# A change to a kernel

A Trainium2 kernel in Tile. Each change is traced through the code before it is run; then its result is given, and at the end why.

## The inputs

From the reference program:

~~~python
D_MODEL = 1024
BATCH = 1
SEQ = 2048
DEPTH = 2
N_META = 16
BLOCK = 128
N_PAD = BLOCK - N_META
NORM_EPS = 1e-6
NEG = -1e30
SB_HEADS = 8
SB_DIM = 64
SB_WIDTH = SB_HEADS * SB_DIM
MLA_HEADS = 8
MLA_Q_LORA = 256
MLA_KV_LORA = 128
MLA_NOPE = 64
MLA_ROPE = 32
MLA_V = 64
MLA_WIDTH = MLA_HEADS * MLA_V
ROPE_BASE = 10000.0
SWA_HEADS = 16
SWA_KV_HEADS = 2
SWA_DIM = 64
SWA_WINDOW = 128
SWA_WIDTH = SWA_HEADS * SWA_DIM
EVEN_SPLITS = [SB_WIDTH, SB_WIDTH, SB_WIDTH, SB_WIDTH,
               MLA_Q_LORA, MLA_KV_LORA, MLA_ROPE, MLA_WIDTH]
EVEN_IN = sum(EVEN_SPLITS)
EVEN_OUT = SB_WIDTH + MLA_WIDTH
ODD_SPLITS = [SWA_WIDTH, SWA_KV_HEADS * SWA_DIM, SWA_KV_HEADS * SWA_DIM, SWA_WIDTH]
ODD_IN = sum(ODD_SPLITS)
ODD_OUT = SWA_WIDTH
kernel_name = "hybrid_stickbreak_mla_swa_meta"
_drawn_inputs = setup_inputs
def setup_inputs(seed: int = 0) -> dict:
    key = jax.random.key(seed)
    ks = jax.random.split(key, 13)
    ne = (DEPTH + 1) // 2
    no = DEPTH // 2
    f32 = jnp.float32
    def w(k, shape, fan_in):
        return jax.random.normal(k, shape, f32) * (fan_in ** -0.5)
    def gain(k, shape):
        return 1.0 + 0.05 * jax.random.normal(k, shape, f32)
    return {
        "x": jax.random.normal(ks[0], (BATCH, SEQ, D_MODEL), f32),
        "meta": jax.random.normal(ks[1], (N_META, D_MODEL), f32),
        "norm_g": gain(ks[2], (DEPTH, D_MODEL)),
        "final_g": gain(ks[3], (D_MODEL,)),
        "ev_w_in": w(ks[4], (ne, D_MODEL, EVEN_IN), D_MODEL),
        "ev_q_norm_g": gain(ks[5], (ne, MLA_Q_LORA)),
        "ev_kv_norm_g": gain(ks[6], (ne, MLA_KV_LORA)),
        "ev_w_uq": w(ks[7], (ne, MLA_Q_LORA, MLA_HEADS * (MLA_NOPE + MLA_ROPE)), MLA_Q_LORA),
        "ev_w_ukv": w(ks[8], (ne, MLA_KV_LORA, MLA_HEADS * (MLA_NOPE + MLA_V)), MLA_KV_LORA),
        "ev_w_out": w(ks[9], (ne, EVEN_OUT, D_MODEL), EVEN_OUT),
        "od_w_in": w(ks[10], (no, D_MODEL, ODD_IN), D_MODEL),
        "od_sinks": 0.5 * jax.random.normal(ks[11], (no, SWA_HEADS), f32),
        "od_w_out": w(ks[12], (no, ODD_OUT, D_MODEL), ODD_OUT),
    }
def setup_inputs(seed=0):
    import zlib
    import numpy as np
    out = dict(_drawn_inputs(seed))
    spreads = {}
    factors = {'meta': 2.861, 'ev_q_norm_g': 8.0, 'ev_kv_norm_g': 8.0, 'od_sinks': 11.127}
    for name, (base, spread) in spreads.items():
        noise = np.random.default_rng([zlib.crc32(name.encode()), seed]).standard_normal(out[name].shape)
        drawn = base * np.exp(spread * noise) if base else spread * noise
        out[name] = __import__('jax').numpy.asarray(drawn.astype(out[name].dtype))
    for name, factor in factors.items():
        out[name] = (out[name] * factor).astype(out[name].dtype)
    return out
~~~

## The kernel

This version passes the check below. Parts that the changes do not touch are left out, as marked.

~~~python
import heapq
from contextlib import ExitStack
import numpy as np
import concourse.bass as bass
import concourse.tile as tile
from concourse import mybir
F32 = mybir.dt.float32
F32R = mybir.dt.float32r
AF = mybir.ActivationFunctionType
ALU = mybir.AluOpType
AX = mybir.AxisListType
PSUM = bass.MemoryType.PSUM
# ... lines 13 to 18 left out
PAD = 10
BK = 122
BC = BK + 1
NB = 17
NT = BK * NB
assert PAD + NMETA + SEQ == NT
# ... lines 25 to 27 left out
EV = [512, 512, 512, 512, 256, 128, 32, 512]
EO = [0] + list(np.cumsum(EV))
OH, OD_ = 16, 64
QB = 108
NQB = 19
WIN = 252
EPS = 1e-6
NEG = -1e30
CW = 32.0
MOFF = 384.0
QG = [(0, 1), (1, 5), (5, 9), (9, 13), (13, 17)]
DG = [(0, 4), (4, 8), (8, 11), (11, 14), (14, 17)]
GW = 4 * BK
def constants():
    f = np.float32
    c = {}
# ... lines 44 to 55 stand in the diff
    te[1:BC, 1:] = -(i[:, None] >= i[None, :]).astype(f)
    c["tri"] = te
    ms = np.zeros((P, BK), f)
    ms[1:BC] = np.where(i[:, None] < i[None, :], 0, NEG)
    c["ms"] = ms
    c["mk"], c["mk0"] = mk, mk0
    names = list(c)
    pack = np.concatenate([c[n] for n in names], axis=1)
    off, o = {}, 0
    for n in names:
        off[n] = (o, o + c[n].shape[1])
        o += c[n].shape[1]
    crow = np.zeros((5, 4, NT), f)
    crow[0, 0::2] = 1
    crow[1, 0::2] = -MOFF
    crow[1, 0::2, :PAD] = -2.0 ** 99
    crow[4, 0::2] = 1
    half = ROPE // 2
    inv = np.power(f(10000.0), -np.arange(half, dtype=f) / f(half)).astype(f)
    pos = np.maximum(np.arange(NT) - PAD, 0).astype(f)
    ang = pos[None, :] * inv[:, None]
    cos, sin = (x.astype(f) for x in (np.cos(ang), np.sin(ang)))
    ropek = np.concatenate([cos, cos, -sin, sin], 0)
    ropeq = np.tile(np.stack([cos, sin], 1), (MH, 1, 1))
    slopes = np.power(f(2.0), f(-8.0) * (np.arange(OH, dtype=f) + f(1)) / f(OH)).astype(f)
    bias = np.zeros((3, QB, WIN), f)
    q = np.arange(QB)[:, None]
    w = np.arange(WIN)[None, :]
    srel = w - NMETA - 128
    d = (q - srel).astype(f)
    for v, lo in enumerate((0, -QB, -100000)):
        ok = (d >= 0) & (d < 128) & (srel >= lo) & (w >= NMETA)
        bias[v] = np.where(ok, -d, NEG)
        bias[v, :, :NMETA] = -(q + NMETA - np.arange(NMETA)[None, :]).astype(f)
    slo = np.zeros((P, 8 + 2 * OH), f)
# ... lines 91 to 94 left out
    return dict(crow=crow, pack=pack, off=off, ropek=ropek, ropeq=ropeq, bias=bias, slo=slo, slopes=slopes)
# ... lines 96 to 106 left out
def attention_plan():
    ops = []
    def buf(ring):
        b = Buf()
        b.ring, b.users = ring, 0
        return b
    def op(kind, s, m, eng, cost, deps, acq=(), rel=(), alt=None, late=()):
        o = Op()
        o.kind, o.s, o.m, o.eng, o.cost, o.alt = kind, s, m, eng, cost, alt
        o.deps = [(d, HEAD.get((d.kind, kind), 0)) for d in deps if d is not None] + [(d, DMA_NS) for d in late]
        o.acq, o.rel, o.outs = acq, [], []
        for b in rel:
            use(o, b)
        ops.append(o)
        return o
    def use(o, b):
# ... lines 123 to 131 stand in the diff
        return n / 1.2 + 85
    def gps(n):
        return n * 2.1 + 190
    groups = [(p, g) for p in range(NPAIR) for g in (4, 3, 2, 1, 0)]
    qk_s = qk_m = None
    q_ends, done, gdone, i = [], {}, [], 0
    for gi, (p, g) in enumerate(groups):
        G = Group()
        G.p, G.g, G.i = p, g, gi
        G.b0, G.b1 = QG[g]
        G.n = (G.b1 - G.b0) * BK
        G.acc = [None, None]
# ... lines 144 to 150 stand in the diff
            s.first, s.last = t == 0, t == G.b1 - 1
            s.bs, s.bm = G.b1 - 1 - t, t
            s.js, s.jm = max(s.bs - G.b0, 0) * BK, max(s.bm - G.b0, 0) * BK
            s.ns, s.nm = G.n - s.js, G.n - s.jm
            s.zp, s.sp, s.h, s.l, s.a, s.ms, s.pt = ([None, None] for _ in range(7))
            late_s, late_m = ([x] if s.first and x else [] for x in gate)
            if p and g == 4:
                for late, b in ((late_s, s.bs), (late_m, s.bm)):
                    late += next(done[p - 1, x] for x in RELOAD if group_of(b) in RELOAD[x])
# ... lines 160 to 167 stand in the diff
                o = op("lo", s, m, "Pool", gps(s.ns), [o], [b_l], [b_sp], alt=("DVE", 2.2 * dve(s.ns)))
                o = tri[m] = op("tri", s, m, "PE", pe(2, s.ns), [o], rel=[b_h, b_l])
# ... lines 170 to 184 stand in the diff
                    acc[m], b_acc[m] = x, b_p
                else:
                    o = op("acc", s, m, "Pool", gps(s.nm), [x, acc[m]], rel=[b_p], alt=("DVE", 2.2 * dve(s.nm)))
                    acc[m] = o
                    if t == 1:
# ... lines 190 to 200 stand in the diff
                done[p, g].append(op("rm", s, 0, "Pool", gps(G.n), [o, og], rel=[b_og, b_rd]))
                gdone.append(done[p, g])
            prev = s
            i += 1
        q_ends.append((qk_s, qk_m))
    for o in ops:
        for d, w in o.deps:
            d.outs.append((o, w))
    return ops
# ... lines 210 to 218 stand in the diff
       ("Pool", "ACT"): 80}
def list_schedule(ops, rank=RANK, move=MOVE, rings=RINGS):
    engines = ("PE", "ACT", "DVE", "Pool")
    held = {r: [] for r in rings}
    users, wait, rt, pri = {}, {}, {}, {}
    ready = {e: [] for e in engines}
    for i, o in enumerate(ops):
        wait[o], rt[o] = len(o.deps), 0
        pri[o] = (o.s.i + rank[o.kind] + rank["head"] * o.m, i)
        for b in o.rel:
            users[b] = b.users
        if not o.deps:
            ready[o.eng].append(o)
    busy = {e: 0 for e in engines}
    out, events, tick, now = [], [], 0, 0
    while len(out) < len(ops):
        again = True
        while again:
            again = False
            for e in engines:
# ... lines 239 to 241 left out
                for src in engines:
                    for o in ready[src]:
                        own = src == e
                        if rt[o] > now or not own and (not o.alt or o.alt[0] != e or busy[src] - now < move[o.kind]):
# ... lines 246 to 248 left out
                        k = (pri[o][0] + (0 if own else rank["other"]), pri[o][1])
                        if best is None or k < best[0]:
                            best = (k, o, src)
                if best:
                    _, o, src = best
                    ready[src].remove(o)
# ... lines 255 to 257 left out
                    busy[e] = now + (o.cost if src == e else o.alt[1])
# ... lines 259 to 264 left out
        while True:
            now, _, what, x = heapq.heappop(events)
# ... lines 267 to 284 left out
def build(tc, a, off, upto=99):
    nc = tc.nc
    V, S, G, T = nc.vector, nc.scalar, nc.gpsimd, nc.tensor
# ... lines 288 to 300 left out
    def pool(st, name, bufs, space=None, right=False):
        kw = dict(reuse_waits="tile") if space != DRAM else {}
# ... lines 303 to 313 left out
    d_sk = [dt_(f"d_sk{p}", [64, 4, NB * BC], F32R) for p in range(NPAIR)]
# ... lines 315 to 317 left out
    d_v = dt_("d_v", [BC, NB, 512])
    d_mv = dt_("d_mv", [BK, NB, 512])
    d_sg = [dt_(f"d_sg{p}", [P, NT]) for p in range(8)]
    d_og = [dt_(f"d_og{g}", [P, 8, (b1 - b0) * BK]) for g, (b0, b1) in enumerate(QG)]
# ... lines 322 to 329 left out
    ident = cst.tile([P, P], F32, name="ident")
# ... lines 331 to 339 left out
    def split(hi, lo, src, heng=None, leng=None):
        (heng or V).tensor_copy(hi, src)
        (leng or G).tensor_tensor(lo, src, f(hi), op=ALU.subtract)
# ... lines 343 to 345 left out
    def dense(ps, wh, wl, xh, xl, c0, c1, m0, m1, hook=None):
        k_n = wh.shape[1]
        o = ps[:m1 - m0, :c1 - c0]
        for k in range(k_n):
            T.matmul(o, wh[:, k, m0:m1], xh[:, k, c0:c1], start=(k == 0), stop=False)
            T.matmul(o, wh[:, k, m0:m1], xl[:, k, c0:c1], start=False, stop=False)
            T.matmul(o, wl[:, k, m0:m1], xh[:, k, c0:c1], start=False, stop=(k == k_n - 1))
# ... lines 353 to 355 left out
    def dense_tm(ps, xh, xl, r0, r1, wh, wl, c0, c1):
        k_n = wh.shape[1]
        o = ps[:r1 - r0, :c1 - c0]
        for k in range(k_n):
            T.matmul(o, xh[:, k, r0:r1], wh[:, k, c0:c1], start=(k == 0), stop=False)
            T.matmul(o, xh[:, k, r0:r1], wl[:, k, c0:c1], start=False, stop=False)
            T.matmul(o, xl[:, k, r0:r1], wh[:, k, c0:c1], start=False, stop=(k == k_n - 1))
        return o
    def silu(pool_, ps, n):
        g = pool_.tile([P, 512], F32, tag="sl", name="sl", bufs=2)[:, :n]
        V.tensor_scalar(g, ps, -1.0, 88.0, op0=ALU.mult, op1=ALU.min)
# ... lines 367 to 369 left out
        V.tensor_tensor(g, ps, g, op=ALU.mult)
        return g
    def load_w(wp, rp, src, c0, n, g, segs=None, eng=None):
        raw = rp.tile([P, KT, P], F32, tag="raw", name="raw")[:, :, :n]
        for (s0, s1, o0) in (segs or [(c0, c0 + n, 0)]):
            dma(raw[:, :, o0:o0 + s1 - s0], src[:, s0:s1].rearrange("(k p) c -> p k c", p=P))
        if g is not None:
            (eng or G).tensor_tensor(raw, raw, g.unsqueeze(2).to_broadcast([P, KT, n]), op=ALU.mult)
        wh = wp.tile([P, KT, P], F32R, tag="wh", name="wh")[:, :, :n]
        wl = wp.tile([P, KT, P], F32R, tag="wl", name="wl")[:, :, :n]
        split(wh, wl, raw)
        return wh, wl
    b2 = ExitStack()
    MSC = float((NOPE + ROPE) ** -0.5)
    plan = list_schedule(attention_plan())
    groups = sorted({o.s.G.i: o.s.G for o in plan}.values(), key=lambda g: g.i)
    slots = dict(big=0, small=0)
    KS = {}
    p0, p1 = off["tri"][0], off["mk0"][1]
    def open_b2():
        nonlocal qps, kp0, cp, rnd
        qps = [pool(b2, "qp0", 1), None]
        cp_ = pool(b2, "cp", 1)
# ... lines 393 to 400 stand in the diff
            alloc_k(0, g, "early")
        load_qs(groups[0])
        load_k(0, 4, mla=False)
        load_qm(groups[0])
        load_k(0, 0, sb=False)
        load_mk(0, 1)
    qps = kp0 = kps = cp = None
    rnd = {}
    def C(n):
        return cp[:, off[n][0] - p0:off[n][1] - p0]
    def early(p, g, x):
        return p == 0 and (x in (0, 2) if g == 4 else x in (1, 3) if g == 0 else x == 1 and g == 1)
    def alloc_k(p, g, when="all"):
        nb = QG[g][1] - QG[g][0]
        w, size = ("small", 2) if g == 0 else ("big", 5)
# ... lines 416 to 419 left out
        for x, (t, sh, dt) in enumerate((("k", [P, 4, nb * BC], F32R), ("mk", [98, 4, nb * BK], F32R),
# ... lines 421 to 425 left out
    def load_mk(p, g):
        c0, c1 = QG[g][0] * BK, QG[g][1] * BK
        mk = KS[p, g][2]
        for m in range(2):
            dma(mk[0:64, 2 * m:2 * m + 2], d_mk[:, NPAIR * m + p, :, c0:c1])
        dma(mk[64:98], d_kr[:, :, c0:c1])
    def load_mv(p, g):
        dma(KS[p, g][4][:BK], d_mv[:, QG[g][0]:QG[g][1], p * P:(p + 1) * P])
    def load_k(p, g, sb=True, mla=True):
        c0, c1 = QG[g][0] * BK, QG[g][1] * BK
        _, k, mk, v, mv = KS[p, g]
        if sb:
            for j in range(2):
                dma(k[64 * j:64 * j + 64], d_sk[p][:, :, QG[g][0] * BC:QG[g][1] * BC])
# ... lines 440 to 442 left out
        if sb:
            dma(v[:BC], d_v[:, QG[g][0]:QG[g][1], p * P:(p + 1) * P])
    def load_qs(G):
        c0, n = G.b0 * BK, G.n
        G.q = qps[G.i % 2].tile([P, 2, GW], F32R, tag="q", name="q")
        dma(G.q[:, :, :n], d_sq[G.p][:, :, c0:c0 + n])
    def load_qm(G):
        c0, n = G.b0 * BK, G.n
        G.mq = qps[G.i % 2].tile([98, 4, GW], F32R, tag="mq", name="mq")
# ... lines 452 to 455 left out
    with ExitStack() as st:
# ... lines 457 to 461 left out
        ust.enter_context(tc.manual_schedule(engines={E_.PE, E_.Activation, E_.DVE, E_.Pool, E_.SP}))
# ... lines 463 to 473 left out
        with ExitStack() as st2:
# ... lines 475 to 481 left out
            def load_x0(b):
                xt = xts[b] = tmp.tile([P, D], F32, tag="xt", name="xt", bufs=3)
                if b == 0:
                    V.memset(xt[0:32], 0.0)
                    dma(xt[32:BK], a["x"][0, 32 - PAD - NMETA:BK - PAD - NMETA])
                    dma(xt[PAD + NMETA:32], a["x"][0, 0:32 - PAD - NMETA])
                    dma(xt[PAD:PAD + NMETA], a["meta"])
                else:
                    r = b * BK - PAD - NMETA
                    dma(xt[:BK], a["x"][0, r:r + BK])
            def scale0(b):
# ... lines 493 to 497 left out
                V.tensor_scalar(xt[:BK], xt[:BK], sq[:BK], None, op0=ALU.mult)
            def trans0(b):
                tps[b] = [ps_t.tile([P, 512], F32, tag="nt", name="nt") for _ in range(2)]
                xt = xts.pop(b)
                for k in range(KT):
                    T.transpose(tps[b][k // 4][:, (k % 4) * BK:(k % 4 + 1) * BK], xt[:BK, k * P:(k + 1) * P],
                                ident[:BK, :BK])
            def evac0(b):
                tp, c = tps.pop(b), slice(b * BK, (b + 1) * BK)
                for j in range(2):
# ... lines 508 to 512 left out
                    for i, k in enumerate(k4):
                        V.scalar_tensor_tensor(xl[:, k, c], o[i], g[i], f(xh[:, k, c]), op0=ALU.mult, op1=ALU.subtract)
# ... lines 515 to 535 left out
            dma(ident, a["pack"][:, off["ident"][0]:off["ident"][1]])
# ... lines 537 to 540 left out
            for t, src in ((gT[1], a["norm_g"][1]), (qng, a["ev_q_norm_g"][0]), (kng, a["ev_kv_norm_g"][0])):
                dma(t, src.rearrange("(k p) -> p k", p=P))
            warm = ps_v.tile([P, 512], F32, tag="v", name="warm")
            for i in range(14):
                T.matmul(warm[:, :P], ones, ones, start=(i == 0), stop=(i == 13))
# ... lines 546 to 590 left out
        def col0(i):
            kind, p = COLS[i]
            return dict(q=EO[0], k=EO[1], g=EO[3], m=EO[7])[kind] + p * P
        def col_w(i):
            return load_w(wp, rp, win, col0(i), P, None)
        def col_unit(i, w, b0, b1, tmp, hook=None, stg=None):
            kind, p = COLS[i]
            c0, c1 = b0 * BK, b1 * BK
# ... lines 599 to 606 left out
            if kind == "k":
                u = t[:, :, :(b1 - b0) * BC].rearrange("p s (b c) -> p s b c", c=BC)
                G.memset(f(u[:, :, :, 0:1]), 0.0)
                hi, lo = (u[:, i, :, 1:] for i in range(2))
                o = o.rearrange("p (b c) -> p b c", c=BK)
            else:
                hi, lo = (t[:, i, :n] for i in range(2))
            S.activation(hi, o, AF.Copy, scale=x)
            V.scalar_tensor_tensor(lo, o, x, f(hi), op0=ALU.mult, op1=ALU.subtract)
# ... lines 616 to 619 left out
            else:
                for m in range(2):
                    dma(d_sk[p][:, 2 * m:2 * m + 2, b0 * BC:b1 * BC], t[64 * m:64 * m + 64, :, :(b1 - b0) * BC])
        with ExitStack() as st2:
# ... lines 624 to 629 left out
            def rope_evac(x1, x2, c1, c2, op, n, t, t12=(("rt1", tmp, 1), ("rt2", tmp, 1))):
                m = x1.shape[0]
                t1, t2 = (y.tile([P, 512], F32, tag=x, name=x, bufs=z)[:m, :n] for x, y, z in t12)
                V.tensor_tensor(t1, x1, c1, op=ALU.mult)
                V.tensor_tensor(t2, x2, c2, op=ALU.mult)
                V.tensor_tensor(t1, t1, t2, op=op)
                split(t[:m, 0, :n], t[:m, 1, :n], t1)
            def latent(ws, c0, n, before=None, between=None):
                nk = len(ws)
                cf, sq = [], []
                for j in range(nk):
# ... lines 641 to 648 left out
                    (V if j else G).tensor_tensor(q[:, :n], c[:, :n], c[:, :n], op=ALU.mult)
                    cf.append(c)
                    sq.append(q)
                if nk == 2:
                    V.tensor_tensor(sq[0][:, :n], sq[0][:, :n], sq[1][:, :n], op=ALU.add)
                return cf, sq[0]
            def latent_norm(cp_, cf, sq, gs, n):
                nk = len(cf)
                ss = ps_x.tile([P, 512], F32, tag="x", name="pss")
                T.matmul(ss[:, :n], ones, sq[:, :n], start=True, stop=True)
# ... lines 659 to 663 left out
                for j in range(nk):
                    V.scalar_tensor_tensor(cf[j][:, :n], cf[j][:, :n], gs[:, j:j + 1], r[:, :n],
                                           op0=ALU.mult, op1=ALU.mult)
                    split(ch[:, j, :n], cl[:, j, :n], cf[j][:, :n], leng=(V, G)[j])
                return ch, cl
            def kr_unit(w, c0, n):
                ps = ps_x.tile([P, 512], F32, tag="x", name="pskr")
                for k in range(KT):
                    both = (ps[:, :n], w[:, k], xh[:, k, c0:c0 + n])
                    high = (ps[0:64, :n], w[:, k, 0:64], xl[:, k, c0:c0 + n])
                    for i, x in enumerate((both, high) if k == 0 else (high, both)):
                        T.matmul(*x, start=(k == 0 and i == 0), stop=(k == KT - 1 and i == 1), skip_group_check=True)
                return ps
            def kr_out(ps, c0, n, tab):
# ... lines 678 to 681 left out
                V.tensor_tensor(t0[0:64, :n], ps[0:64, :n], u[0:64, :n], op=ALU.add)
                rope_evac(t0[0:32, :n], t0[32:64, :n], tab[0:32, 0, :n], tab[32:64, 0, :n], ALU.add, n, t)
                for i in range(2):
                    dma(d_kr[0:32, 2 * i:2 * i + 2, c0:c0 + n], t[:, :, :n])
            def up_nope(w, ch, cl, c0, n, dst):
                dv = dst.rearrange("r (m p) s c -> r m p s c", m=2)
                for pp in range(2):
                    t = stage(n)
                    for i in range(2):
                        p = 2 * pp + i
# ... lines 692 to 694 left out
                    for m in range(2):
                        dma(dv[0:64, m, 2 * pp:2 * pp + 2, :, c0:c0 + n].rearrange("r p s c -> r (p s) c"),
                            t[64 * m:64 * m + 64].rearrange("r p s c -> r (p s) c"))
            def kv_up(c0, n, ch, cl):
                up_nope(wk, ch, cl, c0, n, d_mk)
                b0 = c0 // BK
                nb = n // BK
                for i in range(nb):
# ... lines 703 to 709 left out
                    if i % 2 or i == nb - 1:
                        dma(d_mv[:, b0 + i - i % 2:b0 + i + 1], vt[:BK, :i % 2 + 1])
            def q_up(c0, n, ch, cl):
# ... lines 713 to 718 left out
                for t, (c1, c2, op) in enumerate(((cos, sin, ALU.subtract), (sin, cos, ALU.add))):
# ... lines 720 to 726 left out
            SEG = [(b0 * BK, (b1 - b0) * BK) for b0, b1 in DG]
# ... lines 728 to 732 left out
            prev = None
            for g, (c0, n) in enumerate(SEG):
# ... lines 735 to 746 left out
                if prev:
                    kv_up(*prev)
                prev = (c0, n) + latent_norm(kvp, *lat, kng, n)
# ... lines 750 to 752 left out
            def middle():
                wq[1] = split_w(raw_q, V)
                kv_up(*prev)
# ... lines 756 to 765 left out
            first = []
# ... lines 767 to 774 left out
            for c0, n in SEG[1:]:
                if c0 == SEG[-2][0]:
                    raw_c = raw_w([(col0(0), col0(0) + P, 0)])
                if c0 == SEG[1][0]:
                    l0, n0 = lat, SEG[0][1]
                    lat = latent(wq, c0, n, lambda: first.extend([0, n0, *latent_norm(qp, *l0, qng, n0)]))
                    prev = first
# ... lines 782 to 785 left out
                q_up(*prev)
                prev = (c0, n) + latent_norm(qp, *lat, qng, n)
            for j in range(2):
                col_unit(0, nxt, DG[j][0], DG[j][1], None, None, stage)
            q_up(*prev)
            ust.close()
        with ExitStack() as st2:
# ... lines 793 to 802 left out
            V.tensor_copy(ident_b, ident)
            low = mxp.tile([P, 1], F32, name="low", bufs=1)
            G.memset(low, 2 * NEG)
# ... lines 806 to 808 left out
            msk0 = mxp.tile([P, BK - PAD], F32, name="msk0", bufs=1)
            dma(msk0, a["pack"][:, off["mq0"][0] + PAD:off["mq0"][1]])
            def mla_max():
                row = None
                for p in range(NPAIR):
                    for m in range(2):
# ... lines 815 to 817 left out
                        G.memset(mc, 2 * NEG)
                        for g in (4, 3, 2, 1, 0):
                            b0, b1 = QG[g]
                            n = (b1 - b0) * BK
                            Q = mxp.tile([96, GW], F32R, tag="mxq", name="mxq")
                            dma(Q[:, :n], d_mq[0:96, NPAIR * m + p, 0, b0 * BK:b1 * BK])
                            for b in range(b0, b1):
                                hi_, i = (b + 1) * BK, 0
                                while hi_ > PAD:
                                    lo_ = max(PAD, hi_ - 512)
# ... lines 828 to 830 left out
                                    T.matmul(o, Q[:, (b - b0) * BK:(b - b0 + 1) * BK], K[:, lo_:hi_], start=True, stop=True)
                                    if i == 0:
                                        msk = msk0[:BK] if b == 0 else mskd[:BK, 512 - w:]
                                        V.tensor_tensor_reduce(o, o, msk, 1.0, low[:BK], op0=ALU.add,
# ... lines 835 to 845 left out
                        V.tensor_scalar(mn[:BK], mx[:BK], -1.0, None, op0=ALU.mult)
                        def row(mn=mn, h=NPAIR * m + p):
                            ps = ps_x.tile([P, 512], F32, tag="x", name="psr")
                            T.matmul(ps[:NB, :BK], mn[:BK], ident_b[:BK, :BK], start=True, stop=True)
# ... lines 850 to 863 left out
            for i in range(len(COLS)):
                cur, nxt = nxt, (col_w(i + 1) if i + 1 < len(COLS) else None)
                for j, (b0, b1) in enumerate(DG):
                    if i > 0:
                        col_unit(i, cur, b0, b1, tmp, hook)
                    elif j > 1:
                        col_unit(i, cur, b0, b1, tmp)
            assert credit[0] < -1e6
    if upto < 2:
        b2.close()
        es.close()
        return dict(d_sq=d_sq, d_sk=d_sk, d_mq=d_mq, d_mk=d_mk, d_v=d_v, d_mv=d_mv, d_sg=d_sg)
    with b2:
# ... lines 877 to 882 left out
        ps_a = pool(b2, "psa", 1, PSUM)
        def load_sg(G):
            c0, n = G.b0 * BK, G.n
            G.sg = sgp.tile([P, 2, GW], F32, tag="sg", name="sg")
            for i in range(2):
                dma(G.sg[:, i, :n], d_sg[4 * i + G.p][:, c0:c0 + n])
        def work(tag, bufs, dt=F32):
            return tp.tile([P, GW], dt, tag=tag, name=tag, bufs=bufs)
        def loc(b):
            kg = group_of(b)
            return kg, b - QG[kg][0]
        def qks(s, m):
            kg, bi = loc(s.bs)
            k = KS[s.G.p, kg][1]
            c = slice(bi * BC, (bi + 1) * BC)
# ... lines 898 to 908 stand in the diff
        def carry(s, m):
            n, k = s.ns, s.prev.ns
            V.tensor_scalar(s.sp[m][0:1, n - k:n], s.prev.zp[m][0:1, :k], -1.0 / CW, None, op0=ALU.mult)
        def high(s, m, on):
            n, sp = s.ns, s.sp[m]
            h = s.h[m] = work(f"h{m}", 2, F32R)
            if on == "ACT":
                S.activation(h[:BC, :n], sp[:BC, :n], AF.Copy)
            else:
                V.tensor_copy(h[:BC, :n], sp[:BC, :n])
        def low(s, m, on):
            n = s.ns
            l = s.l[m] = work(f"l{m}", 2, F32R)
            on_(on).tensor_tensor(l[:BC, :n], s.sp[m][:BC, :n], f(s.h[m][:BC, :n]), op=ALU.subtract)
        def tri(s, m):
            n, z = s.ns, s.zp[m]
            T.matmul(z[:BC, :n], rnd["tri"][:BC], s.h[m][:BC, :n], start=False, stop=False, skip_group_check=True)
            T.matmul(z[:BC, :n], rnd["tri"][:BC], s.l[m][:BC, :n], start=False, stop=True, skip_group_check=True)
# ... lines 927 to 933 stand in the diff
            v = KS[s.G.p, kg][3]
            for m in range(2):
                T.matmul(s.G.av[64 * m:64 * m + 64, s.js:s.G.n], v[:BC, bi, 64 * m:64 * m + 64], s.a[m][:BC, :s.ns],
                         start=s.first, stop=s.last, skip_group_check=True)
        def put(g):
            return S if g.i + 2 >= len(groups) else nc.sync
        def ogs(s, m):
            n = s.G.n
            og = work("og", 2)
            V.tensor_tensor(og[:, :n], s.G.av[:, :n], s.G.sg[:, 0, :n], op=ALU.mult)
            put(s.G).dma_start(d_og[s.G.g][:, s.G.p], og[:, :n])
        def qkm(s, m):
            kg, bi = loc(s.bm)
            k = KS[s.G.p, kg][2]
            c = slice(bi * BK, (bi + 1) * BK)
            q = s.G.mq[:, :, s.jm:s.G.n]
            ms = s.ms[m] = ps_m.tile([P, 512], F32, tag="ms", name="ms")
# ... lines 951 to 964 stand in the diff
                prev, g.acc[m] = g.acc[m], work(f"acc{m}", 3)
# ... lines 966 to 972 stand in the diff
            v = KS[s.G.p, kg][4]
            for m in range(2):
                T.matmul(s.G.mav[64 * m:64 * m + 64, s.jm:s.G.n], v[:BK, bi, 64 * m:64 * m + 64], s.pt[m][:BK, :s.nm],
                         start=s.first, stop=s.last)
        def ogm(s, m):
            n = s.G.n
            og = s.G.og = work("og", 2)
            V.tensor_tensor(og[:, :n], s.G.mav[:, :n], s.G.sg[:, 1, :n], op=ALU.mult)
        def den(s, m):
            g = s.G
            dn = g.dn = ps_m.tile([P, 512], F32, tag="ms", name="dn")
            for i in range(2):
                T.matmul(dn[64 * i:64 * i + 64, :g.n], ones[:BK, :64], g.acc[i][:BK, :g.n], start=True, stop=True)
        def rden(s, m):
            g, n = s.G, s.G.n
            r = g.r = work("rd", 1)
            S.activation(r[:, :n], g.dn[:, :n], AF.Copy)
        def recip(s, m):
            r = s.G.r[:, m * BK:(m + 1) * BK]
            V.reciprocal(r, r)
        def rmul(s, m):
# ... lines 994 to 1001 stand in the diff
        load_mv(0, 1)
        load_k(0, 3, mla=False)
        load_k(0, 2)
        load_k(0, 1, mla=False)
        load_k(0, 3, sb=False)
        load_k(0, 0, mla=False)
        load_k(0, 4, sb=False)
        load_qs(groups[1])
        load_qm(groups[1])
        load_sg(groups[0])
        load_sg(groups[1])
        with tc.manual_schedule(engines={E_.PE, E_.Activation, E_.DVE, E_.Pool}):
            for o in plan:
                RUN[o.kind](o.s, o.m, *([o.on] if o.alt else []))
                g = o.s.G
                nxt = groups[g.i + 2] if g.i + 2 < len(groups) else None
                if nxt and o.s.last and o.m == 1 and o.kind in ("qks", "qkm"):
                    (load_qs if o.kind == "qks" else load_qm)(nxt)
                if o.kind not in ("ogs", "rm"):
# ... lines 1021 to 1030 left out
    if upto < 3:
        es.close()
        return dict(d_og=d_og)
# ... lines 1034 to 1042 left out
    cst_, pst_, wst, vst, mst = (ExitStack() for _ in range(5))
    mst.enter_context(tc.manual_schedule(engines={E_.PE, E_.Activation, E_.DVE, E_.Pool, E_.SP}))
# ... lines 1045 to 1051 left out
    def load_x(b):
        xt = xts[b] = tmp.tile([P, D], F32, tag="xt", name="xt")
        if b == 0:
            G.memset(xt[0:32], 0.0)
            dma(xt[PAD:PAD + NMETA], a["meta"])
            dma(xt[PAD + NMETA:BK], a["x"][0, 0:BK - PAD - NMETA])
        else:
            r = b * BK - PAD - NMETA
# ... lines 1060 to 1076 left out
        G.tensor_tensor(l, raw, f(h), op=ALU.subtract)
    def out_mm(b, j, k):
        h, l, o = part(b * BK)
        r, ps = slice(b * BK - o, (b + 1) * BK - o), pss[b][:, j]
        T.matmul(ps[:BK], h[:, k, r], wo[j][k][0], start=(k == 0), stop=False)
        T.matmul(ps[:BK], h[:, k, r], wo[j][k][1], start=False, stop=False)
        T.matmul(ps[:BK], l[:, k, r], wo[j][k][0], start=False, stop=(k == KT - 1))
# ... lines 1084 to 1088 left out
    def add(b):
        xt, ps = xts[b], pss[b]
        for j in range(2):
            V.tensor_tensor(xt[:BK, 512 * j:512 * (j + 1)], ps[:BK, j], xt[:BK, 512 * j:512 * (j + 1)], op=ALU.add)
# ... lines 1093 to 1097 left out
    def turn(b):
        xt = xts.pop(b)
        tp = nts[b] = ps_t.tile([P, 2, 512], F32, tag="nt", name="nt")
        for k in range(KT):
            T.transpose(tp[:, k // 4, (k % 4) * BK:(k % 4 + 1) * BK], xt[:BK, k * P:(k + 1) * P], ident[:BK, :BK])
    def place(b, rows=None):
# ... lines 1104 to 1106 left out
        T.matmul(ps[:, :BK], rss.pop(b)[:BK].to_broadcast([BK, P]), ident[:BK, :BK], start=True, stop=True)
        rs = tmp1.tile([P, BK], F32, tag="rs", name="rs", bufs=1)
        V.tensor_copy(rs, ps[:, :BK])
        src = [tp[:, j, :4 * BK].rearrange("p (k c) -> p k c", k=4) for j in range(2)]
        for j in range(2):
            V.tensor_tensor(src[j], src[j], rs.unsqueeze(1).to_broadcast([P, 4, BK]), op=ALU.mult)
            S.activation(h[:, 4 * j:4 * j + 4, c], src[j], AF.Copy)
        for j in range(2):
            V.tensor_tensor(l[:, 4 * j:4 * j + 4, c], src[j], f(h[:, 4 * j:4 * j + 4, c]), op=ALU.subtract)
    first = [QG[4][0] + i for i in range(3)]
    fourth = first[-1] + 1
# ... lines 1118 to 1128 left out
    for b in first:
        pss[b] = ps_v.tile([P, 2, 512], F32, tag="o", name="pso")
    for k in range(KT):
# ... lines 1132 to 1136 left out
        else:
            loaded.append(pieces.pop(0))
            load_og(*loaded[-1])
            load_x(first[k + 2 - KT])
        for b in first:
# ... lines 1142 to 1144 left out
    b4, b0 = seq[-2:]
    slots = [(b, j) for b in seq[:-2] for j in range(2)] + [(b4, 0), (b0, 0), (b4, 1), (b0, 1)]
    loads, adds, moves = first[2:] + seq, list(first), []
    when = {first[0]: -2, first[1]: -2}
    for t, (b, j) in enumerate(slots):
        step()
        new = []
        while adds and when.get(adds[0], t) < t - (1 < t < 4) and adds[0] not in (b4, b0):
            new.append(adds.pop(0))
            add(new[-1])
        if t == 0:
            pss[first[0]] = pss[first[1]]
# ... lines 1157 to 1159 left out
        if t == 0:
            turn(first[0])
# ... lines 1162 to 1182 left out
    R0 = PAD + NMETA
# ... lines 1184 to 1206 left out
    def w1_part(w, k):
        g = gT[1][:, k:k + 1]
        S.activation(w[0][:, k], w[2][:, k], AF.Copy, scale=g)
        V.scalar_tensor_tensor(w[1][:, k], w[2][:, k], g, f(w[0][:, k]), op0=ALU.mult, op1=ALU.subtract)
# ... lines 1211 to 1247 left out
    with ExitStack() as st2:
        w = w1_load([(1024, 1024 + P, 0)])
        for b in (b4, b0):
            add(b)
# ... lines 1252 to 1264 left out
        V.tensor_tensor(sinks, sink, slo[:, 8 + OH:], op=ALU.mult)
        TM = [(PAD, TA[0][1])] + TA[1:]
        for x, (c0, c1) in enumerate(TB[::-1] + TM[::-1]):
            n = c1 - c0
            if x in (1, 3):
                b = b4 if x == 1 else b0
# ... lines 1271 to 1287 left out
        def v_rows(vT, c0, n):
            pt = ps_t.tile([P, 2, 512], F32, tag="nt", name="nt")[:, 0].rearrange("p (a b) -> p a b", a=4)
# ... lines 1290 to 1293 left out
            for i in range(cnt):
                T.transpose(pt[:m, i], vT[:, i0 + m * i:i0 + m * (i + 1)], ident)
            if i0:
                T.transpose(pt[:i0, 3], vT[:, :i0], ident)
                V.tensor_copy(vt[:i0, 3], pt[:i0, 3])
                dma(d_vm, vt[:i0, 3])
            V.tensor_copy(vt[:m, :cnt], pt[:m, :cnt])
            x0 = c0 + i0 - R0 + P
            dma(d_v1[x0:x0 + n - i0].rearrange("(i p) c -> p i c", p=m), vt[:m, :cnt])
        last = None
        for (c0, c1) in TB + TM:
            n = c1 - c0
            o = dense1(psd(), w, c0, c1)
            if last:
                v_rows(*last)
            vT = tmp.tile([P, 512], F32, tag="vT", name="vT")
            S.activation(vT[:, :n], o, AF.Copy)
            last = (vT, c0, n)
        w = w1(heads(0, 0))
        v_rows(*last)
        cst_.close()
        d_q1v = d_q1.rearrange("(s i) h c -> i h s c", s=2)
        for i in range(8):
# ... lines 1317 to 1320 left out
            for (c0, c1) in TB + TA if i < 7 else TA + TB:
# ... lines 1322 to 1326 left out
                V.scalar_tensor_tensor(t[:, 1, :n], o, slo[:, i:i + 1], f(t[:, 0, :n]), op0=ALU.mult, op1=ALU.subtract)
# ... lines 1328 to 1333 left out
    if upto < 5:
        bst.close()
        es.close()
        return dict(d_q1=d_q1, d_kk=d_kk, d_v1=d_v1)
    with ExitStack() as st2, tc.manual_schedule(engines={E_.PE, E_.Activation, E_.DVE, E_.Pool}):
# ... lines 1339 to 1355 left out
        def scores(u):
# ... lines 1357 to 1361 left out
            den = tmp.tile([P, 4], F32, tag="den", name="den")
            nm = tmp.tile([P, 4], F32, tag="nm", name="nm")
            se = tmp.tile([P, 4], F32, tag="se", name="se")
            if half == 0 and kv == 0 and n > 0:
                V.scalar_tensor_tensor(b.B[:, 0:NMETA], ones[:QB, 0:NMETA], float(-b.t0), mb, op0=ALU.mult, op1=ALU.add)
            outs = []
            for hh in range(4):
# ... lines 1369 to 1373 left out
                T.matmul(o, q, b.kk[:, 2 * kv, :ww], start=(hh % 2 == 0), stop=False, skip_group_check=True)
                T.matmul(o, q, b.kk[:, 2 * kv + 1, :ww], start=False, stop=True, skip_group_check=True)
            for hh in range(4):
                h = h0 + hh
                V.tensor_tensor_reduce(s_sb[:nq, hh, :ww], outs[hh], b.B[:nq, :ww], 1.0, sinks[:nq, h:h + 1],
                                       op0=ALU.add, op1=ALU.max, accum_out=mx[:nq, hh:hh + 1])
            V.tensor_tensor(nm[:nq], mx[:nq], slo[:nq, 8 + h0:12 + h0], op=ALU.mult)
            V.tensor_tensor(se[:nq], sink[:nq, h0:h0 + 4], nm[:nq], op=ALU.add)
            return nm, den, se
        def exps(u, nm, den, se):
            b = blks[u[0]]
            nq, ww, s_sb = b.nq, b.ww, S_[u]
            for hh in range(4):
                h = 8 * u[2] + 4 * u[1] + hh
                S.activation(s_sb[:nq, hh, :ww], s_sb[:nq, hh, :ww], AF.Exp, bias=nm[:nq, hh:hh + 1], scale=SLOPES[h],
                             accum_out=den[:nq, hh:hh + 1])
            S.activation(se[:nq], se[:nq], AF.Exp)
        def scale(u, nm, den, se):
            b = blks[u[0]]
            nq, ww, s_sb = b.nq, b.ww, S_[u]
            V.tensor_tensor(den[:nq], den[:nq], se[:nq], op=ALU.add)
            V.reciprocal(den[:nq], den[:nq])
            G.tensor_tensor(s_sb[:nq, :, :ww], s_sb[:nq, :, :ww],
                            den[:nq].unsqueeze(2).to_broadcast([nq, 4, ww]), op=ALU.mult)
        def trans(u):
# ... lines 1399 to 1401 left out
            for j, (w0, w1_) in enumerate(((0, P), (P, b.ww))):
                tps = ps_t.tile([P, 4, QB], F32, tag="pt", name="pt")
                for hh in range(4):
                    T.transpose(tps[:w1_ - w0, hh, :nq], s_sb[:nq, hh, w0:w1_], ident[:nq, :nq])
                pt = PT[n, half, kv, j] = tmp.tile([P, 4, QB], F32, tag=f"pt{kv}{j}", name="ptsb")
                if j == 0:
                    S.activation(pt[:w1_ - w0, :, :nq], tps[:w1_ - w0, :, :nq], AF.Copy)
                else:
                    V.tensor_copy(pt[:w1_ - w0, :, :nq], tps[:w1_ - w0, :, :nq])
        def attend(n, half):
            b = blks[n]
            nq, nk, t0 = b.nq, b.nk, b.t0
            av = ps_v.tile([P, 4, QB], F32, tag="av", name="av1")
            for j, (v, m) in enumerate(((b.v1, P), (b.v2, nk))):
                for kv in range(2):
                    pt = PT.pop((n, half, kv, j))
                    T.matmul(av[64 * kv:64 * kv + 64, :, :nq], v[:m, 64 * kv:64 * kv + 64], pt[:m, :, :nq],
# ... lines 1419 to 1421 left out
            if c > 0:
                og = tmp.tile([P, 4, QB], F32, tag="og", name="og", bufs=1)
                V.tensor_copy(og[:, :, :c], av[:, :, :c])
                dma(d_o[:, hs, t0:t0 + c], og[:, :, :c])
            if c < nq:
                V.tensor_copy(ogw["last"][:, hs, t0 + c - LAST * P:t0 + nq - LAST * P], av[:, :, c:nq])
        def gates():
            order_ = [(i, A) for A in (True, False) for i in range(8)]
            w = wg
            for y, (i, A) in enumerate(order_):
# ... lines 1432 to 1442 left out
                for x, (c0, c1) in enumerate(groups):
# ... lines 1444 to 1449 left out
                    for k in range(KT):
                        for z, (wt, xt) in enumerate(((w[0], h), (w[0], l), (w[1], h))):
                            T.matmul(ps[:, :n], wt[:, k], xt[:, k, c0 - o:c1 - o], start=(k == 0 and z == 0),
# ... lines 1453 to 1460 left out
        def gate_evac(ps, i, x0, n):
            g1 = tmp.tile([P, 488], F32, tag="sl1", name="sl1", bufs=3)
            def s1():
                V.tensor_scalar(g1[:, :n], ps[:, :n], -1.0, 88.0, op0=ALU.mult, op1=ALU.min)
# ... lines 1465 to 1468 left out
            def s3():
                V.tensor_tensor(g1[:, :n], ps[:, :n], g1[:, :n], op=ALU.mult)
# ... lines 1471 to 1477 left out
        def load_wout(k):
# ... lines 1479 to 1490 left out
            def lo():
                G.tensor_tensor(ol, ogw["raw"], f(oh), op=ALU.subtract)
            return ld, [hi, lo]
        def open_late():
            bst.close()
            lp = ogw["pool"] = pool(st2, "late", 2, right=True)
            ogw["fg"] = lp.tile([P, D], F32, name="fg", bufs=1)
            dma(ogw["fg"], a["final_g"].unsqueeze(0).to_broadcast([P, D]))
            ogw["last"] = lp.tile([P, 8, P], F32, name="last", bufs=1)
            ogw["open"] = True
        def prepare(i):
# ... lines 1502 to 1504 left out
            else:
                lp = ogw["pool"]
                th, tl = [lp.tile([P, 8, P], F32R, tag=t, name=t, bufs=3) for t in ("ogh", "ogl")]
                raw = ogw["last"] if i == LAST else lp.tile([P, 8, P], F32, tag="raw", name="raw")
# ... lines 1509 to 1516 left out
            def mul():
                e.tensor_tensor(raw, raw, gt, op=ALU.mult)
            def hi():
                V.tensor_copy(th, raw)
            def lo():
# ... lines 1522 to 1525 left out
            if i < LAST:
                for x, fn in enumerate((mul, hi, lo, put)):
                    later((2 if i else 4) + x, fn)
            else:
                for fn in (mul, hi, lo, put):
                    fn()
        def project(i, th, tl):
# ... lines 1533 to 1537 left out
            for j in range(2):
# ... lines 1539 to 1543 left out
                for k in range(KT):
                    for x, (l, r) in enumerate(((th, oh), (th, ol), (tl, oh))):
                        T.matmul(ps, l[:, k], r[:, k, c], start=(k == 0 and x == 0), stop=(k == KT - 1 and x == 2))
                        yield 216
                def add(ps=ps, c=c):
                    V.tensor_tensor(xt[:, c], ps, xt[:, c], op=ALU.add)
# ... lines 1550 to 1552 left out
                later(1, add)
            later(2, lambda: (final if i < LAST else final_last)(i, xt))
            state["done"] += 1
        def square(xt, c):
# ... lines 1557 to 1562 left out
            if c.start:
                V.tensor_tensor(ogw["xg"], xt[:, c], ogw["fg"][:, c], op=ALU.mult)
        def final_last(i, xt):
            ss, yt = tmp.tile([P, 1], F32, tag="ss", name="ss"), ogw["yt"]
            V.tensor_tensor(ss, ogw["ss"][:, 0:1], ogw["ss"][:, 1:2], op=ALU.add)
            rstd(ss, P, 1.0 / D)
            V.scalar_tensor_tensor(yt[:, :512], xt[:, :512], ss, ogw["fg"][:, :512], op0=ALU.mult, op1=ALU.mult)
# ... lines 1570 to 1572 left out
        def final(i, xt):
# ... lines 1574 to 1578 left out
            def out():
                V.scalar_tensor_tensor(yt, xt, ss, ogw["fg"], op0=ALU.mult, op1=ALU.mult)
# ... lines 1581 to 1584 left out
        state = dict(open=0, split=0, ready=0, prepared=0, done=0, credit=2500.0, spent=0.0)
        queue = [gates()]
        TOTAL = 8 * 3 * 8 * (SEQ / 2.4 + 15) + (LAST + 1) * 48 * 216
        def fill(limit):
# ... lines 1589 to 1601 left out
            if "open" in ogw:
                top = LAST + 1 if limit else LAST
                while state["prepared"] < min(state["ready"], state["done"] + 3, top) and state["split"] < 2:
# ... lines 1605 to 1629 left out
        while state["done"] <= LAST or due:
# ... lines 1631 to 1654 left out
~~~

## The check

Each version is built for the chip and then run in the instruction-level simulator with its race detector on. The run must end, and the outputs must be finite and agree with the reference within bounds. A version can fail by a data race, a semaphore race, a deadlock, NaN or inf, wrong values, a read of memory that it has not written, or a refusal by the build. The simulator fills memory that was never written with NaN and refuses most reads of bytes that still belong to an earlier tile. Tile gives a tile its slot at its first write; tiles of one tag take their slots in the order in which the code first writes them, while other ready work may be reordered; a deadlock over slots is found when the kernel is built.

## Change 1, to the kernel above

~~~diff
--- before.py
+++ after.py
@@ -44,12 +44,12 @@
     i = np.arange(BK)
     c["ident"] = np.eye(P, dtype=f)
     mk = np.zeros((P, BK), f)
-    mk[:BK] = np.where(i[:, None] > i[None, :], NEG, 0)
+    mk[:BK] = i[:, None] <= i[None, :]
     mk0 = mk.copy()
-    mk0[:, :PAD] = 0
+    mk0[:, :PAD] = 1
     for n, m in (("mq", mk), ("mq0", mk0)):
         c[n] = np.zeros((P, BK), f)
-        c[n][:BK] = m[:BK].T
+        c[n][:BK] = np.where(m[:BK].T > 0, 0, NEG)
     te = np.zeros((P, BC), f)
     te[:BC, 0] = -1
     te[0] = -CW
@@ -123,9 +123,9 @@
         o.rel.append(b)
         b.users += 1
     def pe(passes, n):
-        return passes * (n / 2.24 + 4)
+        return passes * max(n / 2.24 + 6, 107)
     def pair(n):
-        return n / 0.56 + 102
+        return 4 * (n / 2.38 + 2) + 140
     def dve(n):
         return n / 0.96 + 69
     def act(n):
@@ -144,7 +144,7 @@
         gate = q_ends[gi - 2] if gi > 1 else [None, None]
         b_av, b_mav = buf("av"), buf("mav")
         tri, b_tri, acc, b_acc = ([None, None] for _ in range(4))
-        prev = av = mav = None
+        prev = av = None
         for t in range(G.b1):
             s = Step()
             s.G, s.t, s.i, s.prev = G, t, i, prev
@@ -160,8 +160,11 @@
             aa, bz = [], []
             for m in range(2):
                 b_zp, b_a, b_sp, b_h, b_l = (buf(f"{x}{m}") for x in ("zp", "a", "sp", "h", "l"))
-                qk_s = op("qks", s, m, "PE", pe(2, s.ns) + (52 if s.bs >= G.b0 else 0), [qk_s], [b_zp], late=late_s)
-                o = op("e", s, m, "ACT", act(s.ns), [qk_s], [b_sp])
+                qk_s = op("qks", s, m, "PE", pe(2, s.ns), [qk_s], [b_zp], late=late_s)
+                o = qk_s
+                if s.bs >= G.b0:
+                    o = op("z", s, m, "DVE", 270, [o])
+                o = op("e", s, m, "ACT", act(s.ns), [o], [b_sp])
                 if prev:
                     o = op("c", s, m, "DVE", dve(prev.ns) + 60, [o, tri[m]], rel=[b_tri[m]])
                 o = op("h", s, m, "DVE", dve(s.ns) + 200, [o], [b_h], alt=("ACT", act(s.ns)))
@@ -170,15 +173,13 @@
                 b_tri[m] = b_zp
                 aa.append(op("a", s, m, "ACT", act(s.ns), [o], [b_a], [b_zp]))
                 bz.append(b_a)
-            o = av = op("avs", s, 0, "PE", pair(s.ns), aa + [av], [b_av] if s.first else [], bz)
-            if s.last:
-                b_og = buf("og")
-                done[p, g] = [op("ogs", s, 0, "DVE", dve(G.n), [o], [b_og], [b_av, b_og], late=gdone[-2] if gi > 1 else ())]
             pp, bp = [], []
             for m in range(2):
                 b_ms, b_p = buf("ms"), buf(f"acc{m}" if s.first else f"p{m}")
-                qk_m = op("qkm", s, m, "PE", pe(3, s.nm) + (52 if s.bm >= G.b0 else 0), [qk_m], [b_ms], late=late_m)
+                qk_m = op("qkm", s, m, "PE", pe(3, s.nm), [qk_m], [b_ms], late=late_m)
                 x = op("p", s, m, "ACT", act(s.nm), [qk_m], [b_p], [b_ms])
+                if s.bm >= G.b0:
+                    x = op("pm", s, m, "DVE", 270, [x])
                 pp.append(x)
                 bp.append(b_p)
                 if s.first:
@@ -190,11 +191,14 @@
                         use(o, b_acc[m])
                         b_acc[m] = buf(f"acc{m}")
                         o.acq = [b_acc[m]]
-            o = mav = op("avm", s, 0, "PE", pair(s.nm), pp + [mav], [b_mav] if s.first else [], bp)
+            o = av = op("av", s, 0, "PE", pair(s.ns) + pair(s.nm) + 180, aa + pp + [av], [b_av, b_mav] if s.first else [],
+                        bz + bp)
             if s.last:
+                b_og = buf("og")
+                done[p, g] = [op("ogs", s, 0, "DVE", dve(G.n), [o], [b_og], [b_av, b_og], late=gdone[-2] if gi > 1 else ())]
                 b_dn, b_og, b_rd = buf("ms"), buf("og"), buf("rd")
                 og = op("ogm", s, 0, "DVE", dve(G.n), [o], [b_og], [b_mav], late=gdone[-2] if gi > 1 else ())
-                o = op("dn", s, 0, "PE", pair(G.n), acc, [b_dn], b_acc)
+                o = op("dn", s, 0, "PE", pair(G.n) + 180, acc, [b_dn], b_acc)
                 o = op("rd", s, 0, "ACT", act(G.n), [o], [b_rd], [b_dn])
                 for m in range(G.b1 - G.b0):
                     o = op("rc", s, m, "DVE", 8 * dve(BK) - 400, [o])
@@ -210,9 +214,9 @@
 DMA_NS = 6000
 RINGS = dict(zp0=2, zp1=2, a0=2, a1=2, sp0=2, sp1=2, h0=2, h1=2, l0=2, l1=2, av=1, mav=1, ms=2,
              p0=2, p1=2, acc0=3, acc1=3, og=2, rd=1)
-RANK = dict(qks=-8.69, e=-1.0, rc=5.0, c=0.83, h=6.8, lo=-5.92, tri=-1.18, a=3.58, avs=1.76, ogs=-0.44, qkm=-1.61, p=3.19, acc=8.47, avm=1.59, ogm=7.44, dn=1.64, rd=-5.97, rm=-9.39, head=0.74, other=-3.4)
-MOVE = dict(lo=922, acc=1386, h=1245)
-HEAD = {("lo", "tri"): -200, ("a", "avs"): -40, ("p", "avm"): -40}
+RANK = dict(qks=-5.12, z=3.0, e=6.78, rc=-14.5, c=-8.79, h=30.95, lo=-11.62, tri=-1.69, a=7.61, av=4.0, ogs=13.94, qkm=-3.42, p=5.87, pm=3.0, acc=-21.83, ogm=15.74, dn=1.3, rd=-0.65, rm=-0.05, head=1.03, other=-4.61)
+MOVE = dict(lo=685, acc=2297, h=121)
+HEAD = {("lo", "tri"): -200, ("a", "av"): -40, ("p", "av"): -40}
 LAT = {("PE", "PE"): 0, ("PE", "ACT"): 200, ("PE", "DVE"): 200, ("PE", "Pool"): 250, ("ACT", "ACT"): 95,
        ("ACT", "PE"): 250, ("ACT", "DVE"): 200, ("ACT", "Pool"): 195, ("DVE", "DVE"): 60, ("DVE", "PE"): 320,
        ("DVE", "ACT"): 180, ("DVE", "Pool"): 230, ("Pool", "Pool"): 60, ("Pool", "PE"): 80, ("Pool", "DVE"): 80,
@@ -393,8 +397,8 @@
         kp0 = pool(b2, "kp0", 1)
         cp = cp_.tile([P, p1 - p0], F32, name="cp")
         dma(cp, a["pack"][:, p0:p1])
-        for n in ("ident", "tri", "ms", "mk", "mk0"):
-            src = ident if n == "ident" else C(n)
+        for n in ("tri",):
+            src = C(n)
             rnd[n] = cp_.tile([P, src.shape[1]], F32R, name=n + "_r")
             V.tensor_copy(rnd[n], src)
         for g in (4, 3, 2, 1, 0):
@@ -898,11 +902,12 @@
             q = s.G.q[:, m, s.js:s.G.n]
             zp = s.zp[m] = ps_z.tile([P, 512], F32, tag=f"z{m}", name=f"zp{m}")
             T.matmul(zp[:BC, :s.ns], k[:, 2 * m, c], q, start=True, stop=False)
-            T.matmul(zp[:BC, :s.ns], k[:, 2 * m + 1, c], q, start=False, stop=(s.bs < s.G.b0))
-            if s.bs >= s.G.b0:
-                T.matmul(zp[:BC, :BK], rnd["ident"][:BC, :BC], rnd["ms"][:BC], start=False, stop=True)
+            T.matmul(zp[:BC, :s.ns], k[:, 2 * m + 1, c], q, start=False, stop=True)
         def on_(e):
             return V if e == "DVE" else G
+        def zmask(s, m):
+            z = s.zp[m][:BC, :BK]
+            V.tensor_tensor(z, z, C("ms")[:BC], op=ALU.add)
         def soft(s, m):
             sp = s.sp[m] = work(f"sp{m}", 2)
             S.activation(sp[:BC, :s.ns], s.zp[m][:BC, :s.ns], AF.Exp); S.activation(sp[:BC, :s.ns], sp[:BC, :s.ns], AF.Ln, bias=1.0)
@@ -927,7 +932,10 @@
         def aexp(s, m):
             x = s.a[m] = work(f"a{m}", 2)
             S.activation(x[:BC, :s.ns], s.zp[m][:BC, :s.ns], AF.Exp)
-        def avs(s, _):
+        def values(s, _):
+            avs(s)
+            avm(s)
+        def avs(s):
             if s.first:
                 s.G.av = ps_a.tile([P, 512], F32, tag="av", name="av")
             kg, bi = loc(s.bs)
@@ -951,14 +959,16 @@
             o = ms[:BK, :s.nm]
             T.matmul(o, k[0:98, 2 * m, c], q[0:98, 2 * m], start=True, stop=False)
             T.matmul(o, k[0:96, 2 * m + 1, c], q[0:96, 2 * m], start=False, stop=False)
-            T.matmul(o, k[0:96, 2 * m, c], q[0:96, 2 * m + 1], start=False, stop=(s.bm < s.G.b0))
-            if s.bm >= s.G.b0:
-                T.matmul(ms[:BK, :BK], rnd["ident"][:BK, :BK], rnd["mk0" if s.bm == 0 else "mk"][:BK], start=False, stop=True)
+            T.matmul(o, k[0:96, 2 * m, c], q[0:96, 2 * m + 1], start=False, stop=True)
         def pexp(s, m):
             pt = s.pt[m] = work(f"acc{m}", 3) if s.first else work(f"p{m}", 2)
+            V.tensor_scalar(s.ms[m][:BK, :s.nm], s.ms[m][:BK, :s.nm], 500.0, None, op0=ALU.min)
             S.activation(pt[:BK, :s.nm], s.ms[m][:BK, :s.nm], AF.Exp, scale=MSC)
             if s.first:
                 s.G.acc[m] = pt
+        def pmask(s, m):
+            x = s.pt[m][:BK, :BK]
+            V.tensor_tensor(x, x, C("mk0" if s.bm == 0 else "mk")[:BK], op=ALU.mult)
         def accum(s, m, on):
             n, g, eng = s.nm, s.G, on_(on)
             if s.t == 1:
@@ -966,7 +976,7 @@
                 eng.tensor_tensor(g.acc[m][:BK, :n], prev[:BK, :n], s.pt[m][:BK, :n], op=ALU.add)
             else:
                 eng.tensor_tensor(g.acc[m][:BK, s.jm:g.n], g.acc[m][:BK, s.jm:g.n], s.pt[m][:BK, :n], op=ALU.add)
-        def avm(s, _):
+        def avm(s):
             if s.first:
                 s.G.mav = ps_a.tile([P, 512], F32, tag="mav", name="mav")
             kg, bi = loc(s.bm)
@@ -994,8 +1004,8 @@
             g, n = s.G, s.G.n
             G.tensor_tensor(g.og[:, :n], g.og[:, :n], g.r[:, :n], op=ALU.mult)
             put(g).dma_start(d_og[g.g][:, 4 + g.p], g.og[:, :n])
-        RUN = dict(qks=qks, e=soft, c=carry, h=high, lo=low, tri=tri, a=aexp, avs=avs, ogs=ogs,
-                   qkm=qkm, p=pexp, acc=accum, avm=avm, ogm=ogm, dn=den, rd=rden, rc=recip, rm=rmul)
+        RUN = dict(qks=qks, z=zmask, e=soft, c=carry, h=high, lo=low, tri=tri, a=aexp, av=values, ogs=ogs,
+                   qkm=qkm, p=pexp, pm=pmask, acc=accum, ogm=ogm, dn=den, rd=rden, rc=recip, rm=rmul)
         left = [2] * len(groups)
         for g in (4, 3, 2, 1, 0):
             alloc_k(0, g, "late")
~~~

### Trace

1. Hunks in order.
 - Constants: `mk` and `mk0` become 0/1, and `mq` and `mq0` are rebuilt from them as 0/NEG.
 - Cost functions `pe` and `pair` change.
 - Plan: adds `z` and `pm` ops on DVE, merges `avs` and `avm` into `av`, and drops `mav`.
 - RANK, MOVE and HEAD get new numbers and keys; RINGS is context.
 - `open_b2`: only `tri` is rounded into `rnd`.
 - `qks` loses its mask matmul; `zmask` adds on PSUM tag `z{m}`.
 - `values` calls both value products.
 - `qkm` loses its mask matmul; `pexp` clamps PSUM tag `ms`; `pmask` multiplies tags `acc{m}`/`p{m}`.
 - RUN is renamed to match.

2. Constants. `mk[:BK] = i[:, None] <= i[None, :]` puts 1.0 where key ≤ query. The old array had NEG where key > query, so the allowed set is the same. `mk0 = mk.copy()` comes before the PAD columns are set to 1, the old zeros. For `mq0`, `np.where(m[:BK].T > 0, 0, NEG)` gives zero in rows 0..9 and a causal rest, as before. The values that `mla_max` sees through `mq`/`mq0` are therefore unchanged. The pack order is still ident, mq, mq0, tri, ms, mk, mk0, and `p0, p1 = off["tri"][0], off["mk0"][1]` still covers tri to mk0.

3. Are the bytes that the new reads take from `cp` written? `dma(cp, a["pack"][:, p0:p1])` fills all 128 partitions. `C("ms")`, `C("mk")` and `C("mk0")` lie inside that range, and `cp` belongs to `b2`, under which the attention runs. `rnd["tri"]` is still written. The printed uses of `rnd["ident"]`, `rnd["ms"]` and `rnd["mk"]` are all removed by the diff.

4. `zmask` geometry. For g=4, b0=13, b1=17, t=0: bs=16, js=366, ns=122, and the slice `zp[:BC, :BK]` is the whole 122-column diagonal. At t=1, bs=15, js=244, ns=244, and the diagonal is the first 122 columns. At t=3, bs=13, js=0, ns=488, again the first 122. At t=4, bs=12 < b0 and no `z` op exists. For g=0, bs=0, ns=122. Both operands are [123,122] fp32. One input is PSUM and one SBUF, which VectorE may take (the Trainium skill's page "PSUM — Partial Sum Buffer" limits it to one PSUM tensor input), and the output is 4-byte.

5. Does `tri`, with `start=False`, still add onto a bank that DVE has rewritten? That PSUM page says VectorE writes neither set nor clear the written bits. The first `qks` matmul starts with the bits cleared and sets them over :BC × :ns; the second adds. The `tri` matmuls cover the same :BC × :n, so they accumulate onto z + mask. Nothing else starts a group in that one-bank tile. The seed problem does not arise, since the bits there were set by the PE.

6. Row 0 of the mask: `ms[1:BC]` is set and row 0 stays zero, so the carry row gains nothing. The k column 0 is memset to zero, so sp row 0 starts at ln 2, and −32·ln 2 scales every weight by 2⁻³². That offset exists identically in both versions. Masked entries give exp(−1e30)=0, ln(1)=0, then a=0, the same as with the matmul mask.

7. MLA clamp: can 0 × inf appear? `qkm` now leaves future keys unmasked, so their scores can be large with gains of 8. The DVE line takes min with 500 before the Exp. MSC = 96^−0.5 = 0.102, so the exponent is at most 51, exp is about 1.5e22, and multiplying by 0 gives 0. No inf is produced.

8. Does the clamp cut a legal score? `T.matmul(o, k[0:98, ...], q[0:98, ...])` includes two extra rows. The key row holds `-MOFF` = −384 and the other a one; the query row that carries the negated maximum is filled by left-out code. Read with `mn = -mx`, allowed scores sit near or below −384, with 884 of room for rounding of the maximum. Pad keys give about −2^99, min leaves them, and exp gives 0. Pad queries keep the ones in `mk0` and their maximum, so their denominators are not zero either.

9. `pmask` geometry. At g=4, t=13, bm=13, jm=0, nm=488: first 122 columns. At t=16, jm=366, nm=122: the whole tile. At g=0, t=0, bm=0 selects `mk0`; at g=1, t=0, bm=0 < 1 and nothing is masked. `pt[:BK,:BK]` was written by the Exp. Both SBUF inputs start at partition 0, so no quadrant hazard arises.

10. Is the product used only after masking? In the plan `x` becomes the `pm` op, and `pp.append(x)` feeds `av`. `acc` depends on `[x, acc[m]]`; for a first step `acc[m], b_acc[m] = x, b_p`, so `dn` in g=0 also waits for `pm`. The emission order is mask, then readers, and Tile orders the engines from tile accesses.

11. Buffers. `z` and `pm` neither acquire nor release. `z` precedes `e`, and `b_zp` is released only by `a` and the next `c`; the clamp lies inside `p`, which releases `b_ms`. `av` acquires `b_av` and `b_mav` on a first step; they are freed by `ogs` and `ogm`, which depend on the previous group's last `av` only, plus og slots and `late`. Tags and counts in RINGS match.

12. Can the merge close a ring cycle? `av` needs a0, a1, p0, p1 of one step. The p ring can fill with steps s and s+1 and ms with s+2, but `av(s)` needs no ms slot; it waits on the stick chain, which does not use p or ms. Once `av` and `acc` of that step have both ended, p is free, then ms moves and `dn` can enter. The first `av` of a group waits for `ogm`, which needs one og slot of two. No cycle follows from the printed lines; the acquisition test at lines 246–248 is left out.

13. Does the extra DVE clamp inside an ACT op threaten a hang? It is emitted right before its Exp, after `qkm`, and waits only on an earlier instruction. A program order in which each wait points backwards cannot loop.

14. Names. Every kind made (qks, z, e, c, h, lo, tri, a, qkm, p, pm, acc, av, ogs, ogm, dn, rd, rc, rm) is in RANK and RUN. `o.on` is passed only where `alt` exists, and `zmask`, `pmask` and `values` take two arguments. `o = qk_s` leaves the `qk_s` chain intact, so q reloads after the last `qks` still follow all readers.

15. K and V reuse: `left` counts ogs and rm, both after the group's last `av`, which now contains both value products. Those readers are therefore emitted before any reload that those two ops gate.

16. Weighing. The riskiest new access is the DVE rewrite of `zp` between PE passes; the unchanged written bits and matching :BC × :n extents close it. The overflow danger is closed by the 500 clamp ahead of Exp. The remaining doubt is the left-out scheduler test and the left-out row that carries the maximum. The forecast is that this version passes.

Verdict before the run: it passes the check (chance of passing: 87 in 100).

### Result

The version passed the check.

## Why change 1 passed

A near version produced NaN or inf:

~~~text
NonfiniteError: dt.float32@ms_9050_set:[[512, 122], [1, 122]]_acted has 4 nonfinite elements, 0.026874496103198062%
~~~

From that version to this one:

~~~diff
--- before.py
+++ after.py
@@ -963,4 +963,5 @@
         def pexp(s, m):
             pt = s.pt[m] = work(f"acc{m}", 3) if s.first else work(f"p{m}", 2)
+            V.tensor_scalar(s.ms[m][:BK, :s.nm], s.ms[m][:BK, :s.nm], 500.0, None, op0=ALU.min)
             S.activation(pt[:BK, :s.nm], s.ms[m][:BK, :s.nm], AF.Exp, scale=MSC)
             if s.first:
~~~

The place most easily broken is `pexp`. Before the change a mask matmul added `mk` or `mk0`, with NEG on future keys, before the Exp. Now `qkm` leaves those keys unmasked, `pexp` takes their Exp, and `pmask` multiplies by 0 only afterwards.

The maximum in the score covers allowed keys only, so a future key may exceed it by any amount. The line that keeps this finite is `V.tensor_scalar(s.ms[m][:BK, :s.nm], s.ms[m][:BK, :s.nm], 500.0, None, op0=ALU.min)`. With MSC = 96^-0.5 the exponent is at most 51.03 and the Exp about 1.5e22, which the 0 in the mask removes.

The near version lacks only that line. Its message names an `ms` tile of 122 by 122: 4 of 14884 elements is 0.02687 %, as printed. That is a step with `s.nm` = 122, the diagonal block. fp32 Exp overflows above about 88.7, a raw score above about 869, and four scores of that block passed it, since the one added line, a min at 500, removes the fault. A later 0 × inf would give NaN (not run).

The rule comes from the code and the message: a mask applied by multiplication after an Exp needs finite input.

On a chip. No chip run of this version is shown, and a pass in the simulator leaves that open.

The trace in hindsight. Step 7 decided it, and names the very overflow that the near run shows. Recounted: 0.102 × 500 = 51, exp about 1.5e22, 384 + 500 = 884, and the offsets 366 and 244 hold.

Step 16 puts the `zp` rewrite above the clamp as the riskiest access; the near run shows the clamp's danger as real.

Step 8 rests partly on the left-out code that fills the maximum row, and step 12 on the left-out acquisition test. The pass settles, for these inputs in the simulator, that no legal score is cut beyond the bounds; that no slot cycle arises is settled when the kernel is built.

To carry over. When an additive mask before an Exp becomes a multiplication after it, check what bounds the unmasked scores: where the row maximum covers only allowed keys, a clamp or another bound must keep the Exp finite without touching legal scores.
